# A change to a kernel

A Trainium2 kernel in Tile for eight cores. Each change is traced through the code before it is run; then its result is given, and at the end why.

## The inputs

From the reference program:

~~~python
D_MODEL = 1024
BATCH = 1
SEQ = 512
DEPTH = 2
HEAD_DIM = 64
MIX_WIDTH = D_MODEL
N_HEADS_TOTAL = MIX_WIDTH // HEAD_DIM
N_HEADS_DIFF = N_HEADS_TOTAL // 4
N_HEADS_DIL = (N_HEADS_TOTAL - N_HEADS_DIFF) // 2
N_HEADS_NA = N_HEADS_TOTAL - N_HEADS_DIFF - N_HEADS_DIL
DIFF_QK_DIM = HEAD_DIM // 2
DIL_PATTERNS = ((128, 1), (512, 4), (2048, 16))
GRID_W = 64
NA_KH = 8
NA_KW = 16
D_FF = 2816
CONV_W = 3
ROPE_THETA = 10000.0
Q_BLOCK = 128
EPS = 1e-6
NEG = -1e30
kernel_name = "hybrid_diff_dilated_neighborhood_encoder"
_drawn_inputs = setup_float32
def setup_float32(seed: int = 0) -> dict:
    key = jax.random.key(0)
    ks = jax.random.split(key, 16)
    D = D_MODEL
    def nrm(k, shape, s):
        return jax.random.normal(k, shape, jnp.float32) * s
    return {
        "x": nrm(ks[0], (BATCH, SEQ, D), 1.0),
        "c": nrm(ks[1], (BATCH, D), 1.0),
        "w_ada": nrm(ks[2], (DEPTH, D, 6 * D), 0.5 * D ** -0.5),
        "b_ada": nrm(ks[3], (DEPTH, 6 * D), 0.02),
        "g_attn": 1.0 + nrm(ks[4], (DEPTH, D), 0.02),
        "w_in": nrm(ks[5], (DEPTH, D, 3 * MIX_WIDTH), D ** -0.5),
        "diff_lambda": nrm(ks[6], (DEPTH, 4, DIFF_QK_DIM), 0.1),
        "diff_subln": 1.0 + nrm(ks[7], (DEPTH, HEAD_DIM), 0.02),
        "na_rpb": nrm(ks[8], (DEPTH, N_HEADS_NA, 2 * NA_KH - 1, 2 * NA_KW - 1), 0.1),
        "w_out": nrm(ks[9], (DEPTH, MIX_WIDTH, D), MIX_WIDTH ** -0.5),
        "g_ffn": 1.0 + nrm(ks[10], (DEPTH, D), 0.02),
        "w_up": nrm(ks[11], (DEPTH, D, 2 * D_FF), D ** -0.5),
        "conv_w": nrm(ks[12], (DEPTH, CONV_W, D_FF), CONV_W ** -0.5),
        "conv_b": nrm(ks[13], (DEPTH, D_FF), 0.02),
        "w_down": nrm(ks[14], (DEPTH, D_FF, D), D_FF ** -0.5),
        "g_final": 1.0 + nrm(ks[15], (D,), 0.02),
    }
def setup_float32(seed=0):
    import zlib
    import numpy as np
    out = dict(_drawn_inputs(seed))
    spreads = {}
    factors = {'g_attn': 8.0,
     'diff_lambda': 8.0,
     'diff_subln': 8.0,
     'na_rpb': 8.0,
     'g_ffn': 6.884,
     'conv_b': 8.0,
     'g_final': 2.849}
    for name, (base, spread) in spreads.items():
        noise = np.random.default_rng([zlib.crc32(name.encode()), seed]).standard_normal(out[name].shape)
        drawn = base * np.exp(spread * noise) if base else spread * noise
        out[name] = __import__('jax').numpy.asarray(drawn.astype(out[name].dtype))
    for name, factor in factors.items():
        out[name] = (out[name] * factor).astype(out[name].dtype)
    return out
def setup_inputs():
    return {k: jnp.asarray(v).astype(jnp.bfloat16) for k, v in setup_float32(0).items()}
~~~

## The kernel

This version passes the check below. Parts that the changes do not touch are left out, as marked.

~~~python
import math
import numpy as np
import concourse.bass as bass
from concourse import mybir
BF = mybir.dt.bfloat16
F16 = mybir.dt.float16
F32 = mybir.dt.float32
ALU = mybir.AluOpType
ACT = mybir.ActivationFunctionType
AX = mybir.AxisListType
NEG = -1e30
GROUPS = [list(range(8))]
EPS = 1e-6
FL = 1088
P_B = ((0, 256), (256, 512))
P_D = ((0, 240), (240, 384), (384, 512))
F_CUTS = (((0, 120), (120, 240)), ((240, 312), (312, 384)), ((384, 512),))
WARM = {"x": 5}
def input_shard_spec():
    ax = ("core_a", "core_b", "hbm")
    return {
        "w_out": (None, None, ax),
        "w_down": (None, ax, None),
        "conv_w": (None, None, ax),
        "conv_b": (None, ax),
        "g_attn": (None, ax),
        "g_ffn": (None, ax),
        "g_final": (ax,),
    }
def _bf(a):
    import ml_dtypes
    return np.ascontiguousarray(a).astype(ml_dtypes.bfloat16)
# ... lines 33 to 77 left out
def kernel(tc, ins, outs):
# ... lines 79 to 91 left out
    with contextlib.ExitStack() as st:
# ... lines 93 to 96 left out
        scr = [nc.dram_tensor(f"toep{l}", (2, 8, FL), BF, kind="Internal") for l in range(2)]
        def T(shape, dt, name, tag=None):
            return wp.tile(shape, dt, name=name, tag=tag or name)
        def W(shape, dt, tag, bufs=None):
            return wk.tile(shape, dt, tag=tag, name=tag, bufs=bufs)
        def mm(tag="mm"):
            return ps.tile([128, 512], F32, tag=tag, name=tag)
        def after(late, early):
            tc.add_manual_dep(late.ins, early.ins.name, mybir.DependencyInfo(mybir.DependencyClass.Sync, mybir.DependencyReason.DATA), reason="keep the DMA queues short for an exchange")
        st.enter_context(tc.manual_schedule(engines={mybir.EngineType.PE, mybir.EngineType.Activation, mybir.EngineType.DVE, mybir.EngineType.SP}))
        wada = [[None] * 6 for l in range(2)]
        def load_ada(l, i, q=sp):
            src = ins["w_ada"][l].rearrange("(p j) (s e f) -> p j s e f", j=8, s=6, e=8)
            wada[l][i] = wp.tile([128, 8, 128], BF, name=f"wada{l}{i}", tag="wada", bufs=10)
            q.dma_start(out=wada[l][i][:], in_=src[:, :, i, bass.ds(pid, 1), :].rearrange("p j e f -> p j (e f)"))
# ... lines 112 to 114 left out
        def load_x(t, q):
            q.dma_start(out=x_n[t][:], in_=ins["x"][0, t * 128:(t + 1) * 128, :])
# ... lines 117 to 129 left out
        dlam = T([128, 2, 128], BF, "dlam")
        pool.dma_start(out=dlam[:], in_=ins["diff_lambda"].rearrange("l a b -> l (a b)").rearrange("(o l) f -> o l f", o=1).to_broadcast([128, 2, 128]))
        subl = T([128, 2, 64], BF, "subl")
        pool.dma_start(out=subl[:], in_=ins["diff_subln"].rearrange("(o l) f -> o l f", o=1).to_broadcast([128, 2, 64]))
        pool.dma_start(out=vec[14:16], in_=ins["g_ffn"][:, :])
        pool.dma_start(out=vec[16:17], in_=ins["g_final"].rearrange("(a f) -> a f", a=1))
        cvec = T([8, 352], BF, "cvec")
        pool.dma_start(out=cvec[0:6], in_=ins["conv_w"].rearrange("l j f -> (l j) f"))
        pool.dma_start(out=cvec[6:8], in_=ins["conv_b"][:, :])
        CHS = ((0, 128), (128, 128), (256, 96))
        win = [T([128, 8, 384], BF, f"win{l}") for l in range(2)]
        def load_win(l, which=(2, 3, 0, 1, 4, 5), gate=None):
            src = ins["w_in"][l].rearrange("(r p) f -> p r f", p=128)
            qa, qb = 64 * pid, 64 * pid + 768 * hiB
            offs = (qa + 1792 * hiA, 768 + qb, 256 + qa + 1920 * hiA, 1152 + qb, 512 + qa + 2048 * hiA, 1536 + qb)
            for i in which:
                o = nc.s_assert_within(offs[i], 0, 3008, skip_runtime_bounds_check_because="pid is in range(8), so every head offset lies in w_in")
                d = sp.dma_start(out=win[l][:, :, 64 * i:64 * i + 64], in_=src[:, :, bass.ds(o, 64)])
                if gate is not None:
                    after(d, gate)
                    gate = None
# ... lines 151 to 156 left out
        def scr_toep(l):
            s = scr[l]
            for dst, h0, n in ((s[1, 6:8], 0, 2), (s[0, 4:8], 2, 4)):
                sp.dma_start(
                    out=dst[:, 49:49 + 15 * 64].rearrange("h (a b) -> h a b", a=15)[:, :, 0:31],
                    in_=ins["na_rpb"][l, h0:h0 + n])
        def load_toep(l):
            for sl in range(2):
                row = scr[l][sl, bass.ds(pid, 1), :]
                sp.dma_start(out=toep[l][:, sl], in_=bass.AP(row.tensor, row.offset + 1, [[1, 128], [1, 896]]))
# ... lines 167 to 206 left out
        wide = T([128, 512], F16, "wide")
        pool.memset(wide[:], 1.0)
        def warm(n):
            if n:
                w = mm()
                for i in range(n):
                    pe.matmul(w[:], lhsT=ones_h[:], rhs=wide[:], start=True, stop=True)
# ... lines 214 to 219 left out
        csf = T([128, 8], F32, "csf")
        dve.scalar_tensor_tensor(csf[:], th[:], 1.0, cf[:], ALU.add, ALU.mult)
        dve.tensor_copy(cs[:, 0], csf[:])
        dve.tensor_tensor(cs[:, 1], csf[:], cs[:, 0], ALU.subtract)
# ... lines 224 to 227 left out
        def vec_cols():
            p = pt.tile([128, 4, 128], BF, tag="tp", name="tpv")
            pe.transpose(p[:, 0, 0:14], vec[0:14], idb[0:14, 0:14])
            dve.tensor_copy(vc[:, 0:14], p[:, 0, 0:14])
        xT = T([128, 8, 512], BF, "xT")
        ms0, rcol0, rms0 = T([128, 4], F32, "ms0"), T([128, 4], F32, "rcol0"), T([128, 4], F32, "rms0")
        def x_sq(t):
            xsq = W([128, 1024], BF, "t1")
            act.activation(xsq[:], x_n[t][:], ACT.Square, accum_out=ms0[:, t:t + 1])
        def x_tr(t):
            p = pt.tile([128, 8, 128], BF, tag="tp", name="tpx")
            for r in range(8):
                pe.transpose(p[:, r], x_n[t][:, 128 * r:128 * r + 128], idb[:])
            if t == 3:
                act.activation(xT[:, 0:4, 128 * t:128 * t + 128], p[:, 0:4], ACT.Copy)
                dve.tensor_copy(xT[:, 4:8, 128 * t:128 * t + 128], p[:, 4:8])
            else:
                dve.tensor_copy(xT[:, :, 128 * t:128 * t + 128], p[:])
        mod = [T([128, 6], F32, f"mod{l}") for l in range(2)]
        gsc = [T([128, 2], F32, f"gsc{l}") for l in range(2)]
        def ada(l, c0, c1, before=None, a=None):
            a = mm() if a is None else a
            if before:
                before()
            n = c1 - c0
            for i in range(c1 - 1, c0 - 1, -1):
                for j in range(8):
                    pe.matmul(a[:, 2 * (i - c0):2 * (i - c0) + 2], lhsT=wada[l][i][:, j], rhs=cs[:, :, j], start=j == 0, stop=j == 7)
            return a
        def ada_post(l, c0, c1, a):
            n = c1 - c0
            s2 = W([128, 6], F32, "ada2", 2)
            av = a[:, 0:2 * n].rearrange("p (n t) -> p n t", t=2)
            dve.tensor_tensor(s2[:, 0:n], av[:, :, 0], vc[:, 6 * l + c0:6 * l + c1], ALU.add)
            dve.tensor_tensor(mod[l][:, c0:c1], av[:, :, 1], s2[:, 0:n], ALU.add)
            for i in (1, 4):
                if c0 <= i < c1:
                    k = 0 if i == 1 else 1
                    dve.scalar_tensor_tensor(gsc[l][:, k:k + 1], mod[l][:, i:i + 1], 1.0, vc[:, 12 + 2 * k + l:13 + 2 * k + l], ALU.add, ALU.mult)
        def gather(dst, src, pat, stream):
            with tc.collective(replica_groups=GROUPS, shared_outs=[d[:] for d in dst], sems=len(dst), stream=stream) as cc:
                for d, s, p_, sem in zip(dst, src, pat, cc.sems):
                    n = cc.remote_dma_broadcast_einops(d[:], s[:], remote_sem=sem, repeat=p_)
                    cc.wait_inc(sem, n, acquire=[d[:]])
        AG = "R p f -> S p R f"
# ... lines 273 to 275 left out
        m0, m0g = T([128, 2], F32, "m0"), T([128, 8, 2], F32, "m0g")
        dve.tensor_copy(m0[:, 0:1], gsc[0][:, 0:1])
        m0i = dve.tensor_copy(m0[:, 1:2], mod[0][:, 0:1])
        gather([m0g], [m0], [AG], "s0")
        load_later(m0i)
# ... lines 281 to 289 left out
        rot16 = T([128, 128], F16, "rot16")
        warm(WARM["x"])
        dve.tensor_scalar(ms0[:], ms0[:], 1.0 / 1024, EPS, ALU.mult, ALU.add)
        pool.tensor_tensor(rcol0[:], ms0[:], mhalf[:, 0:4], ALU.pow)
        def x_norms2(rp0):
            dve.tensor_tensor(rms0[:], ms0[:], rcol0[:], ALU.mult)
            for t in range(4):
                dg_ = W([128, 128], F32, "dg32", 4)
                dve.tensor_scalar(dg_[:], ident[:], rcol0[:, t:t + 1], None, ALU.mult)
                pe.matmul(rp0[:, 128 * t:128 * t + 128], lhsT=ones_f[:], rhs=dg_[:], start=True, stop=True)
                dve.tensor_scalar(drms0[:, t], id16[:], rms0[:, t:t + 1], None, ALU.mult)
            dve.tensor_copy(rot16[:], rotT)
        def x_norms3(rp0):
            act.activation(rstd0[:], rp0[:], ACT.Copy)
            pool.tensor_tensor(cosr[:], cosT, rstd0[:], ALU.mult)
            pool.tensor_tensor(sinr[:], sinT, rstd0[:], ALU.mult)
        lamn, gv = T([128, 2], F32, "lamn"), T([128, 2, 64], F32, "gv")
        isd = mskT[:, 3:4]
        mexp = T([128, 1], F32, "mexp")
        cwc = T([128, 3, 8], F32, "cwc")
        pool.memset(cwc[:], 0.0)
        wsum = T([128, 2, 3], F32, "wsum")
        cdd = [T([128, 9, 128], F16, f"cd{l}") for l in range(2)]
        def conv_diag(l):
            for k in range(3):
                for j in range(3):
                    pool.tensor_scalar(cdd[l][:, 3 * k + j, :], id16[:], cwc[:, k, 3 * l + j:3 * l + j + 1], None, ALU.mult)
        X = T([128, 512], F32, "X")
        def small_consts():
            p = pt.tile([128, 4, 128], BF, tag="tp", name="tpv2")
# ... lines 320 to 326 left out
            for l in range(2):
                dve.tensor_reduce(wsum[:, l], cwc[:, :, 3 * l:3 * l + 3], AX.X, ALU.add)
            for l in range(2):
                lam_init = 0.8 - 0.6 * math.exp(-0.3 * l)
                pr = W([128, 2, 32], F32, "lpr")
                pool.tensor_tensor(pr[:, 0], dlam[:, l, 0:32], dlam[:, l, 32:64], ALU.mult)
                pool.tensor_tensor(pr[:, 1], dlam[:, l, 64:96], dlam[:, l, 96:128], ALU.mult)
                sm = W([128, 2], F32, "lsm")
                dve.tensor_reduce(sm[:], pr[:], AX.X, ALU.add)
                ex = W([128, 2], F32, "lex")
                act.activation(ex[:], sm[:], ACT.Exp)
                df = W([128, 1], F32, "ldf")
                dve.scalar_tensor_tensor(df[:], ex[:, 1:2], -lam_init, ex[:, 0:1], ALU.add, ALU.subtract)
                dve.tensor_tensor(lamn[:, l:l + 1], df[:], isd, ALU.mult)
                g1 = W([128, 64], F32, "lg1")
                pool.tensor_scalar(g1[:], subl[:, l], 1.0 - lam_init, -1.0, ALU.mult, ALU.add)
                pool.tensor_scalar(gv[:, l], g1[:], isd, 1.0, ALU.mult, ALU.add)
        def x_own():
            p = pt.tile([128, 4, 128], BF, tag="tp", name="tpo")
            for t in range(4):
                pe.transpose(p[:, t], xo[:, t], idb[:])
            act.activation(X[:], p[:].rearrange("p a b -> p (a b)"), ACT.Copy)
        shf, shg = T([128, 8, 1], F16, "shf"), T([128, 8, 2], F16, "shg")
        def send_shifts(l):
            if l == 0:
                shs = T([128, 1], F16, "shs0")
                dve.tensor_copy(shs[:], mod[0][:, 3:4])
                gather([shf], [shs], [AG], "s0")
            else:
                shs = T([128, 2], F16, "shs1")
                dve.tensor_copy(shs[:], mod[1][:, 0:4:3])
                gather([shg], [shs], [AG], "s0")
        def ffn_bias(l):
            bgu = T([128, 2, 3], F32, f"bgu{l}")
            cb = T([128, 3], F32, f"cb{l}")
            g = T([128, 3, 514], F16, f"g{l}", "g")
            pool.memset(bgu[:], 0.0)
            b = mm()
            for s in range(2):
                for k, (o, n) in enumerate(CHS):
                    for r in range(8):
                        pe.matmul(b[0:n, 3 * s + k:3 * s + k + 1], lhsT=wup[l][:, r, s, o:o + n], rhs=(shg[:, r, 1:2] if l else shf[:, r]), start=r == 0, stop=r == 7)
                yield
            bv_ = b[:, 0:6].rearrange("p (s k) -> p s k", s=2)
# ... lines 371 to 374 left out
            dve.tensor_tensor(cb[:], wsum[:, l], bgu[:, 0], ALU.mult)
            dve.tensor_tensor(cb[:], cb[:], cwc[:, :, 6 + l], ALU.add)
            yield bgu, cb, cdd[l], g
        def qkv_bias(l, sh):
            b = mm()
            for r in range(8):
                pe.matmul(b[:, 0:384], lhsT=sh(r).to_broadcast([128, 128]), rhs=win[l][:, r], start=r == 0, stop=r == 7)
            o = T([128, 384], F16, f"bqkv{l}", "bqkv")
            act.activation(o[:], b[:, 0:384], ACT.Copy)
            return o
        def rope0_mul(q):
            t1, t2 = W([128, 512], F32, "t1"), W([128, 512], F32, "t2")
            dve.tensor_tensor(t1[:], q[:], cosr[:], ALU.mult)
            dve.tensor_tensor(t2[:], q[:], sinr[:], ALU.mult)
            return t1, t2
        def rope0_mm(tt, dst, s0, s1):
            pe.matmul(dst[:, s0:s1], lhsT=ident[:], rhs=tt[0][:, s0:s1], start=True, stop=False)
            pe.matmul(dst[:, s0:s1], lhsT=rotT, rhs=tt[1][:, s0:s1], start=False, stop=True)
        def vt(l, vq, rb, s0, s1):
            dve.tensor_tensor(vT[:, s0:s1], vq[:, s0:s1], rb, ALU.mult)
        def v_tiles(v):
            tp = pt.tile([128, 4, 128], F16, tag="tp", name="tpvt")
            for k in range(4):
                pe.transpose(tp[:, k], vT[:, 128 * k:128 * k + 128], id16[:])
            act.activation(v[:], tp[:], ACT.Copy)
        class Attn:
            def __init__(self, l, kst, qs, v, oT, bv=None):
                self.bv = bv
                self.l, self.kst, self.qs, self.v, self.oT = l, kst, qs, v, oT
                self.s, self.e, self.nm, self.sm, self.rc, self.x = {}, {}, {}, {}, {}, {}
            def S(self, t, u):
                sl = slice(128 * t, 128 * t + 128)
                bo = 384 - 128 * t
                s = self.s[t, u] = mm()
                slot = 0 if u < 2 else 1
                if u != 1:
                    pe.matmul(s[:], lhsT=anti[:], rhs=toep[self.l][:, slot, bo:bo + 512], start=True, stop=False)
                pe.matmul(s[:], lhsT=self.qs[u][:, sl], rhs=self.kst[slot][:], start=u == 1, stop=True)
            def M(self, t, u):
                if u == 0:
                    self.nm[t] = W([128, 3], F32, "nm", 4)
                    self.sm[t] = W([128, 3], F32, "sm", 4)
                dve.tensor_reduce(self.nm[t][:, u:u + 1], self.s[t, u][:], AX.X, ALU.max, negate=True)
            def E(self, t, u):
                e = self.e[t, u] = W([128, 512], F16, "e", 7)
                act.activation(e[:], self.s[t, u][:], ACT.Exp, bias=self.nm[t][:, u:u + 1], accum_out=self.sm[t][:, u:u + 1])
            def prep(self, t):
                rc = self.rc[t] = W([128, 3], F32, "rc", 4)
                dve.reciprocal(rc[:], self.sm[t][:])
                d0, d1 = W([128, 128], F16, "d0", 3), W([128, 128], F16, "d1", 3)
                dve.tensor_scalar(d0[:], id16[:], rc[:, 0:1], None, ALU.mult)
                dve.tensor_scalar(d1[:], id16[:], rc[:, 1:2], lamn[:, self.l:self.l + 1], ALU.mult, ALU.mult)
                self.x[t, "d"] = d0, d1
            def TB(self, t):
                tb = self.x[t, "tb"] = pt.tile([128, 4, 128], F16, tag="tp", name="tpb")
                for k in range(4):
                    pe.transpose(tb[:, k], self.e[t, 2][:, 128 * k:128 * k + 128], id16[:])
            def TA(self, t):
                ta = self.x[t, "ta"] = pt.tile([128, 4, 128], F32, tag="tp", name="tpa")
                d0, d1 = self.x[t, "d"]
                for k in range(4):
                    ks = slice(128 * k, 128 * k + 128)
                    pe.matmul(ta[:, k], lhsT=self.e[t, 0][:, ks], rhs=d0[:], start=True, stop=False)
                    pe.matmul(ta[:, k], lhsT=self.e[t, 1][:, ks], rhs=d1[:], start=False, stop=True)
            def pB(self, t):
                p = self.x[t, "pB"] = W([128, 4, 128], F16, "pT", 4)
                dve.tensor_copy(p[:], self.x[t, "tb"][:])
            def pA(self, t):
                p = self.x[t, "pA"] = W([128, 4, 128], F16, "pT", 4)
                act.activation(p[:], self.x[t, "ta"][:], ACT.Copy)
            def PV(self, t):
                o = self.x[t, "o"] = mm()
                for s, pT in ((1, self.x[t, "pB"]), (0, self.x[t, "pA"])):
                    for k in range(4):
                        pe.matmul(o[:, 64 * s:64 * s + 64], lhsT=pT[:, k], rhs=self.v[:, k, 64 * s:64 * s + 64], start=k == 0, stop=k == 3 and not (self.bv and s == 0))
                if self.bv:
                    pe.matmul(o[:, 0:64], lhsT=id16[:], rhs=self.bv[0][:], start=False, stop=True)
            def c1a(self, t):
                o = self.x[t, "o"]
                o16 = self.x[t, "o16"] = W([128, 128], F16, "o16", 3)
                sq = W([128, 64], F32, "osq", 2)
                ss = self.x[t, "ss"] = W([128, 1], F32, "oss", 3)
                act.activation(sq[:], o[:, 0:64], ACT.Square, accum_out=ss[:])
            def c1b(self, t):
                o, o16 = self.x[t, "o"], self.x[t, "o16"]
                f1 = self.x[t, "f1"] = W([128, 1], F32, "f1", 3)
                dve.tensor_scalar(f1[:], self.x[t, "ss"][:], 1.0 / 64, EPS, ALU.mult, ALU.add)
                pool.tensor_tensor(f1[:], f1[:], mexp[:], ALU.pow)
                if self.bv:
                    dve.scalar_tensor_tensor(o16[:, 64:128], o[:, 64:128], self.rc[t][:, 2:3], self.bv[1], ALU.mult, ALU.add)
                else:
                    dve.tensor_scalar(o16[:, 64:128], o[:, 64:128], self.rc[t][:, 2:3], None, ALU.mult)
            def c2a(self, t):
                o, o16 = self.x[t, "o"], self.x[t, "o16"]
                dve.scalar_tensor_tensor(o16[:, 0:64], o[:, 0:64], self.x[t, "f1"][:], gv[:, self.l], ALU.mult, ALU.mult)
            def c2b(self, t):
                tp = self.x[t, "tp"] = self.x[t, "o"][:, 256:320].bitcast(F16)
                pe.transpose(tp, self.x[t, "o16"][:], id16[:])
            def c2c(self, t):
                act.activation(self.oT[t // 2][:, 128 * (t % 2):128 * (t % 2) + 128], self.x[t, "tp"], ACT.Copy)
            def it(self, t, mid=None, scores=True, hook=None):
                if t < 3:
                    self.S(t + 1, 0)
                if scores:
                    self.M(t, 0)
                    self.E(t, 0)
                if t >= 2:
                    self.c1b(t - 2)
                if t >= 1:
                    self.prep(t - 1)
                    self.TB(t - 1)
                if t >= 2:
                    self.c2a(t - 2)
                    self.c2b(t - 2)
                if t >= 1:
                    self.TA(t - 1)
                if scores:
                    self.M(t, 1)
                if t >= 2:
                    self.c2c(t - 2)
                if mid:
                    mid()
                if scores:
                    self.E(t, 1)
                if hook:
                    hook()
                if t < 3:
                    self.S(t + 1, 1)
                if t >= 1:
                    self.pA(t - 1)
                    self.pB(t - 1)
                if scores:
                    self.M(t, 2)
                if t >= 1:
                    self.PV(t - 1)
                if scores:
                    self.E(t, 2)
                if t >= 1:
                    self.c1a(t - 1)
                if t < 3:
                    self.S(t + 1, 2)
        def norm_send(l, kind, s0, s1, stream):
            n = s1 - s0
            nt = (n + 127) // 128
            nm = f"{l}{kind}{s0}"
            gi = 0 if kind == "a" else 1
            y = T([128, n], F16, "y" + nm, f"y{kind}{s0}")
            dve.tensor_scalar(y[:], X[:, s0:s1], gsc[l][:, gi:gi + 1], None, ALU.mult)
            yg, sg = T([128, 8, n], F16, "yg" + nm, f"yg{s0}" if kind == "f" else {0: "wl", 240: "dg0", 384: "x_n2"}[s0]), T([128, 8, nt], F32, "sg" + nm, f"sg{kind}{s0}")
            gather([yg], [y], [AG], stream)
            sq = W([128, 272], BF, "xsq1")
            act.activation(sq[:, 0:n], X[:, s0:s1], ACT.Square)
            def stats():
                q = mm()
                s_ = T([128, nt], F32, "ss" + nm, f"ss{kind}{s0}")
                nf = n // 128
                if n % 128:
                    pool.memset(s_[:], 1.0)
                for j in range(nt):
                    m = min(128, n - 128 * j)
                    pe.matmul(q[0:m, j:j + 1], lhsT=sq[:, 128 * j:128 * j + m], rhs=ones_b[:, 0:1], start=True, stop=True)
                dve.tensor_scalar(s_[:, 0:nf], q[:, 0:nf], EPS / 8, None, ALU.add)
                if n % 128:
                    dve.tensor_scalar(s_[0:n % 128, nf:nt], q[0:n % 128, nf:nt], EPS / 8, None, ALU.add)
                gather([sg], [s_], [AG], stream + "s")
            return yg, sg, stats
        def norm_red(sg, n):
            nt = (n + 127) // 128
            ms, rc = W([128, 4], F32, "msr", 3), W([128, 4], F32, "rcs", 3)
            dve.tensor_reduce(ms[:, 0:nt], sg[:].rearrange("p r t -> p t r"), AX.X, ALU.add)
            pool.tensor_tensor(rc[:, 0:nt], ms[:, 0:nt], mhalf[:, 0:nt], ALU.pow)
            return ms, rc, nt
        def norm_diag(mr):
            ms, rc, nt = mr
            dg_ = W([128, 2, 128], F16, "dg16", 3)
            for j in range(nt):
                dve.tensor_scalar(dg_[:, j], id16[:], rc[:, j:j + 1], None, ALU.mult)
            return dg_
        def norm_diag_act(mr):
            ms, rc, nt = mr
            dg_ = W([128, 2, 128], F16, "dg16", 3)
            for j in range(nt):
                act.activation(dg_[:, j], id16[:], ACT.Copy, scale=rc[:, j:j + 1])
            return dg_
        def rope_bias():
            p = mm()
            for i in range(2):
                pe.matmul(p[:, i:i + 1], lhsT=bb1[:, 128 * i:128 * i + 128], rhs=id16[:, 0:1], start=True, stop=True)
            bc = T([128, 2], F16, "bc")
            dve.tensor_copy(bc[:], p[:, 0:2])
            yield
            p2 = mm()
            pe.matmul(p2[:, 0:2], lhsT=rot16[:], rhs=bc[:], start=True, stop=True)
            bc2 = T([128, 4], F32, "bc2")
            dve.tensor_copy(bc2[:, 0:2], p[:, 0:2])
            dve.tensor_copy(bc2[:, 2:4], p2[:, 0:2])
            o = T([128, 2, 512], F16, "ropb", "sinr")
            yield
            for i in range(2):
                t_ = W([128, 512], F16, "t1")
                dve.tensor_scalar(t_[:], sinT, bc2[:, 2 + i:3 + i], None, ALU.mult)
                dve.scalar_tensor_tensor(o[:, i], cosT, bc2[:, i:i + 1], t_[:], ALU.mult, ALU.add)
                yield
            b2 = T([128, 64], F16, "bvA")
            dve.scalar_tensor_tensor(b2[:], bb1[:, 256:320], lamn[:, 1:2], bb1[:, 256:320], ALU.mult, ALU.add)
            yield o, b2
        def norm_rows(dg_, n):
            b = mm()
            for j in range(0, n, 128):
                m = min(128, n - j)
                pe.matmul(b[:, j:j + m], lhsT=ones_h[:], rhs=dg_[:, j // 128, 0:m], start=True, stop=True)
            rb = W([128, 272], F32, "rb", 2)
            act.activation(rb[:, 0:n], b[:, 0:n], ACT.Copy)
            return rb
        def finish_send(i, s0, s1, cuts, stream):
            n = s1 - s0
            nt = len(cuts)
            m = cuts[0][1] - cuts[0][0]
            xq = W([128, 272], BF, "xsq1")
            act.activation(xq[:, 0:n], xfin[:, s0:s1], ACT.Square)
            q, q2 = mm(), mm()
            fs32 = T([128, nt, 65], F32, f"fs{i}")
            fs = fs32[:].bitcast(F16)
            for k, (a, b) in enumerate(cuts):
                pe.matmul(q[0:m, 128 * k:128 * k + 128], lhsT=xfin[:, a:b], rhs=gdiag[:], start=True, stop=True)
            for k, (a, b) in enumerate(cuts):
                pe.matmul(q2[0:m, k:k + 1], lhsT=xq[:, a - s0:b - s0], rhs=ones_b[:, 0:1], start=True, stop=True)
            dve.tensor_copy(fs[0:m, :, 0:128], q[0:m, 0:128 * nt].rearrange("p (t f) -> p t f", t=nt))
            dve.tensor_scalar(fs32[0:m, :, 64], q2[0:m, 0:nt], EPS / 8, None, ALU.add)
            fg32 = T([128, 8, nt * 65], F32, f"fg{i}", ("yg0", "yg256", "x_n3")[i])
            mx = m
            gather([fg32[0:mx]], [fs32[0:mx].rearrange("p a b -> p (a b)")], [AG], stream)
            return fg32, nt, cuts, mx
        otn = iter(range(5))
        def finish_recv(st_):
            fg32, nt, cuts, mx = st_
            fv = fg32[:].rearrange("p r (t f) -> p r t f", t=nt)
            fh = fg32[:].bitcast(F16).rearrange("p r (t f) -> p r t f", t=nt)
            rf, ssf = W([128, 3], F32, "rf", 2), W([128, 3], F32, "ssf", 2)
            dve.tensor_reduce(ssf[0:mx, 0:nt], fv[0:mx, :, :, 64].rearrange("p r t -> p t r"), AX.X, ALU.add)
            pool.tensor_tensor(rf[0:mx, 0:nt], ssf[0:mx, 0:nt], mhalf[0:mx, 0:nt], ALU.pow)
            for k, (a, b) in enumerate(cuts):
                ot = T([128, 8, 128], BF, f"ot{a}", ("wl", "dg0", "wh", "xT", "og0")[next(otn)])
                dve.tensor_scalar(ot[0:mx], fh[0:mx, :, k, 0:128], rf[0:mx, k:k + 1], None, ALU.mult)
                e = 1 if k and a < cuts[k - 1][1] else 0
                (sp, act)[k % 2].dma_start(out=outs[0][0, a + e:b, :], in_=ot[e:mx].rearrange("p r f -> p (r f)"))
        gdiag = T([128, 128], F16, "gdiag")
        xfin = T([128, 512], F16, "xfin", "vT")
        pend = None
        vT = T([128, 512], F16, "vT")
        for l in range(2):
            v = T([128, 4, 128], F16, f"v{l}", "v")
            qs = [T([128, 512], F16, f"qs{l}{u}", f"qs{u}") for u in range(3)]
            if l == 0:
# ... lines 629 to 632 left out
                def w_split(i):
                    cs_ = slice(128 * i, 128 * i + 128)
                    for r in range(8):
                        if r == 0 and i == 1:
                            dve.tensor_scalar(wh[:, r, cs_], win[0][:, r, cs_], m0g[:, r, 0:1], None, ALU.mult)
                        else:
                            act.activation(wh[:, r, cs_], win[0][:, r, cs_], ACT.Copy, scale=m0g[:, r, 0:1])
                        if i < 2:
                            dve.scalar_tensor_tensor(wl[:, r, cs_], win[0][:, r, cs_], m0g[:, r, 0:1], wh[:, r, cs_], ALU.mult, ALU.subtract)
                def proj_w(i, q, r0, r1):
                    for r in range(r0, r1):
                        pe.matmul(q[:], lhsT=wh[:, r, 128 * i:128 * i + 128], rhs=xT[:, r], start=r == 0, stop=False)
                        if i < 2:
                            pe.matmul(q[:], lhsT=wl[:, r, 128 * i:128 * i + 128], rhs=xT[:, r], start=False, stop=False)
                def proj_b(i, q):
                    pe.matmul(q[:], lhsT=bb[:, 128 * i:128 * i + 128], rhs=drms0[:].rearrange("p a b -> p (a b)"), start=False, stop=True)
                kst = [T([128, 512], F16, f"kst{l}{s}", f"kst{s}") for s in range(2)]
                def q_piece(s0, s1):
                    for u in range(3):
                        a_, b_ = (slice(0, 64), slice(64, 128)) if u < 2 else (slice(64, 128), slice(0, 64))
                        act.activation(qs[u][a_, s0:s1], qr[a_, s0:s1], ACT.Copy, scale=mskT[a_, u:u + 1])
                        dve.tensor_copy(qs[u][b_, s0:s1], qs[u][a_, s0:s1])
# ... lines 655 to 670 left out
                rope0_mm(tk, kr, 0, 512)
                dve.tensor_tensor(toep[0][:], toep[0][:], cmT[:], ALU.add)
                w_split(2)
                tq = rope0_mul(qp)
                rope0_mm(tq, qr, *P_B[0])
                act.activation(kst[0][0:64], kr[0:64], ACT.Copy)
                act.activation(kst[1][64:128], kr[64:128], ACT.Copy)
                dve.tensor_tensor(kst[0][64:128], kr[0:64], kst[0][0:64], ALU.subtract)
                dve.tensor_tensor(kst[1][0:64], kr[64:128], kst[1][64:128], ALU.subtract)
                q_piece(*P_B[0])
                vp = mm()
                proj_w(2, vp, 0, 5)
                def v_rest():
                    proj_w(2, vp, 5, 8)
                    proj_b(2, vp)
                    conv_diag(0)
            else:
# ... lines 688 to 690 left out
                def qkv_mm(p, which, r0=0, r1=8):
                    s0, s1 = P_D[p]
                    for i in which:
                        for r in range(r0, r1):
                            pe.matmul(pq[i][:, s0:s1], lhsT=win[1][:, r, 128 * i:128 * i + 128], rhs=pend[p][0][:, r], start=r == 0, stop=r == 7)
                def rows(b, o, dg_, n):
                    for j in range(0, n, 128):
                        m = min(128, n - j)
                        pe.matmul(b[:, o + j:o + j + m], lhsT=ones_h[:], rhs=dg_[:, j // 128, 0:m], start=True, stop=True)
                def rope_mul(i, s0, s1):
                    n = s1 - s0
                    t1, t2 = W([128, 512], F16, "t1"), W([128, 512], F16, "t2")
                    dve.tensor_tensor(t1[:, 0:n], pq[i][:, s0:s1], cosT[:, s0:s1], ALU.mult)
                    dve.tensor_tensor(t2[:, 0:n], pq[i][:, s0:s1], sinT[:, s0:s1], ALU.mult)
                    return t1, t2
                def rope_mm(tt, n):
                    kr = pt.tile([128, 512], F32, tag="tp", name="tpkr")
                    pe.matmul(kr[:, 0:n], lhsT=id16[:], rhs=tt[0][:, 0:n], start=True, stop=False)
                    pe.matmul(kr[:, 0:n], lhsT=rot16[:], rhs=tt[1][:, 0:n], start=False, stop=True)
                    return kr
                rbL = T([128, 512], F32, "rbL", "cosr")
                def kq_ev(i, kr, s0, s1):
                    n = s1 - s0
                    qt = W([128, 272], F16, "qt", 2)
                    dve.tensor_tensor(qt[:, 0:n], kr[:, 0:n], rbL[:, s0:s1], ALU.mult)
                    dst = k16[:, s0:s1] if i else qt[:, 0:n]
                    return qt, dve.tensor_tensor(dst, qt[:, 0:n], rbk[:, i, s0:s1], ALU.add)
                def q_sel(qt, s0, s1, on_act):
                    n = s1 - s0
                    for u in range(3):
                        if on_act:
                            act.activation(qs[u][:, s0:s1], qt[:, 0:n], ACT.Copy, scale=mskT[:, u:u + 1])
                        else:
                            dve.tensor_scalar(qs[u][:, s0:s1], qt[:, 0:n], mskT[:, u:u + 1], None, ALU.mult)
                def v_mm(p, r0, r1):
                    s0, s1 = P_D[p]
                    for r in range(r0, r1):
                        pe.matmul(pq[2][:, s0:s1], lhsT=win[1][:, r, 256:384], rhs=pend[p][0][:, r], start=r == 0, stop=r == 7)
                i0 = norm_red(pend[0][1], 240)
                qa1 = absorb_mm(1, dg1)
                pend[1] = absorb_up(1, qa1)
                qkv_mm(0, (1,))
                pend[1][2]()
                n0 = norm_diag_act(i0)
                qa2 = absorb_mm(2, dg2)
                pend[2] = absorb_up(2, qa2)
                b0 = mm()
                rows(b0, 0, n0, 240)
                act.activation(rbL[:, 0:240], b0[:, 0:240], ACT.Copy)
                tk = rope_mul(1, 0, 240)
                qkv_mm(0, (0,))
                krk = rope_mm(tk, 240)
                pend[2][2]()
                i1 = norm_red(pend[1][1], 144)
                tq = rope_mul(0, 0, 240)
                qkv_mm(1, (1,))
                krq = rope_mm(tq, 240)
                n1 = norm_diag_act(i1)
                kq_ev(1, krk, 0, 240)
                qkv_mm(2, (1,))
                i2 = norm_red(pend[2][1], 128)
                b1 = mm()
                rows(b1, 0, n1, 144)
                tk = rope_mul(1, 240, 512)
                n2 = norm_diag_act(i2)
                krk = rope_mm(tk, 272)
                rows(b1, 144, n2, 128)
                act.activation(rbL[:, 240:512], b1[:, 0:272], ACT.Copy)
                qt, _ = kq_ev(0, krq, 0, 240)
                q_sel(qt, 0, 240, True)
                qkv_mm(1, (0,))
                v_mm(0, 0, 8)
                _, kgate = kq_ev(1, krk, 240, 512)
                load_rest(1, kgate)
            oT = [T([128, 256], F16, f"oT{l}{h}", f"oT{h}") for h in range(2)]
            og = [None, None]
            yc = [None, None]
            def send_o(h):
                og[h] = T([128, 8, 256], F16, f"og{l}{h}", f"og{h}")
                gather([og[h]], [oT[h]], [AG], f"b{h}")
            def out_proj(h):
                s0, s1 = P_B[h]
                q = mm()
                for r in range(8):
                    pe.matmul(q[:, 0:256], lhsT=wout[l][:, r], rhs=og[h][:, r], start=r == 0, stop=r == 7)
                dve.scalar_tensor_tensor(X[:, s0:s1], q[:, 0:256], mod[l][:, 2:3], X[:, s0:s1], ALU.mult, ALU.add)
                yc[h] = norm_send(l, "f", s0, s1, f"c{h}")
            u = T([128, 3, 512], F16, f"u{l}", "u")
            a = T([128, 3, 512], F16, f"a{l}", "a")
            def up_mm(h, ks, ss=(0, 1)):
                s0, s1 = P_B[h]
                yg = yc[h][0]
                qq = []
                for k in ks:
                    o, m = CHS[k]
                    for s in ss:
                        q = mm()
                        for r in range(8):
                            pe.matmul(q[0:m, 0:256], lhsT=wup[l][:, r, s, o:o + m], rhs=yg[:, r], start=r == 0, stop=r == 7)
                        qq.append((q, k, s))
                return qq
            def up_ev(h, qq, rb, only=(0, 1)):
                s0, s1 = P_B[h]
                for q, k, s in qq:
                    if s not in only:
                        continue
                    m = CHS[k][1]
                    dst = g[0:m, k, 1 + s0:1 + s1] if s == 0 else u[0:m, k, s0:s1]
                    dve.tensor_tensor(dst, q[0:m, 0:256], rb[0:m, 0:256], ALU.mult)
            zz = {}
            def glu_a(h, k):
                d0, d1 = P_D[h]
                nd = d1 - d0
                m = CHS[k][1]
                z = mm()
                for j in range(3):
                    pe.matmul(z[0:m, 0:nd], lhsT=cd[0:m, 3 * k + j, 0:m], rhs=g[0:m, k, d0 + j:d1 + j], start=j == 0, stop=j == 2)
                t_ = W([128, 240], F32, "tz", 4)
                act.activation(t_[0:m, 0:nd], z[0:m, 0:nd], ACT.Tanh, bias=cb[0:m, k:k + 1])
                zc = W([128, 240], F32, "zc", 4)
                act.activation(zc[0:m, 0:nd], z[0:m, 0:nd], ACT.Identity, bias=cb[0:m, k:k + 1])
                zz[h, k] = t_, zc
            def glu_b(h, k):
                d0, d1 = P_D[h]
                nd = d1 - d0
                m = CHS[k][1]
                t_, zc = zz[h, k]
                dve.scalar_tensor_tensor(t_[0:m, 0:nd], t_[0:m, 0:nd], 1.0, zc[0:m, 0:nd], ALU.add, ALU.mult)
                dve.scalar_tensor_tensor(a[0:m, k, d0:d1], u[0:m, k, d0:d1], bgu[0:m, 1, k:k + 1], t_[0:m, 0:nd], ALU.add, ALU.mult)
            def down(h, acts=(1, 3, 5, 7)):
                d0, d1 = P_D[h]
                nd = d1 - d0
                dp = T([128, 8, nd], F16, f"dp{l}{h}", ("wl", "wh", "x_n0")[h])
                for j in range(8):
                    q = mm()
                    for k, (o, m) in enumerate(CHS):
                        pe.matmul(q[:, 0:nd], lhsT=wdn[l][0:m, k, 128 * j:128 * j + 128], rhs=a[0:m, k, d0:d1], start=k == 0, stop=k == 2)
                    if j in acts:
                        act.activation(dp[:, j], q[:, 0:nd], ACT.Copy)
                    else:
                        dve.tensor_copy(dp[:, j], q[:, 0:nd])
                dg = T([128, 8, nd], F16, f"dg{l}{h}", ("dg0", "xT", "x_n1")[h])
                with tc.collective(replica_groups=GROUPS, shared_outs=[dg[:]], sems=1, stream=f"d{h}") as cc:
                    (sem,) = cc.sems
                    k = cc.remote_dma_broadcast_einops(dg[:], dp[:], remote_sem=sem, rearrange="R p S f -> S p R f")
                    cc.wait_inc(sem, k, acquire=[dg[:]])
                return dg
            def absorb_mm(h, dg):
                d0, d1 = P_D[h]
                nd = d1 - d0
                q = mm()
                for r in range(8):
                    pe.matmul(q[:, 0:nd], lhsT=id16[:], rhs=dg[:, r], start=r == 0, stop=r == 7)
                return q
            def absorb_up(h, q, l=l):
                d0, d1 = P_D[h]
                nd = d1 - d0
                dve.scalar_tensor_tensor((xfin if l else X)[:, d0:d1], q[:, 0:nd], mod[l][:, 5:6], X[:, d0:d1], ALU.mult, ALU.add)
                if l == 0:
                    return norm_send(1, "a", d0, d1, f"a{h}")
                return finish_send(h, d0, d1, F_CUTS[h], f"f{h}")
            at = Attn(l, kst, qs, v, oT, (bvA, bb1[:, 320:384]) if l else None)
            for u_ in range(3):
                at.S(0, u_)
            if l == 0:
                at.S(1, 0)
                rope0_mm(tq, qr, *P_B[1])
                at.M(0, 0)
                at.E(0, 0)
                at.M(0, 1)
                at.E(0, 1)
                am = ada(0, 2, 6, a=pt.tile([128, 512], F32, tag="tp", name="tpam"))
                at.S(1, 1)
                at.M(0, 2)
                at.E(0, 2)
                at.M(1, 0)
                at.E(1, 0)
                at.M(1, 1)
                at.E(1, 1)
                ada_post(0, 2, 6, am)
                send_shifts(0)
                v_rest()
                at.S(1, 2)
                q_piece(*P_B[1])
                vt(0, vp, rstd0[:], 0, 512)
                at.M(1, 2)
                v_tiles(v)
                at.E(1, 2)
                at.it(1, scores=False)
                x_own()
            else:
                qkv_mm(2, (0,))
                at.M(0, 0)
                at.E(0, 0)
                tq = rope_mul(0, 240, 512)
                v_mm(1, 0, 8)
                krq = rope_mm(tq, 272)
                at.M(0, 1)
                at.E(0, 1)
                qt, _ = kq_ev(0, krq, 240, 512)
                q_sel(qt, 240, 512, False)
                v_mm(2, 0, 8)
                at.S(1, 0)
                at.M(0, 2)
                at.S(1, 1)
                at.E(0, 2)
                vt(1, pq[2], rbL[:], 0, 512)
                at.S(1, 2)
                v_tiles(v)
                at.it(1)
            at.it(2)
            warm(1)
            am = []
            def hook3():
                warm(2)
                if l == 0:
                    am.append(ada(1, 0, 6))
            at.it(3, lambda: send_o(0), hook=hook3)
            warm(3)
            if l == 0:
                ada_post(1, 0, 6, am[0])
                send_shifts(1)
            at.c1b(2)
            at.prep(3)
            at.TB(3)
            warm(2)
            at.c2a(2)
            at.c2b(2)
            at.TA(3)
            at.c2c(2)
            at.pB(3)
            at.pA(3)
            warm(1)
            out_proj(0)
            at.PV(3)
            at.c1a(3)
            at.c1b(3)
            fb = ffn_bias(l)
            if l == 0:
                bb1 = qkv_bias(1, lambda r: shg[:, r, 0:1])
            else:
                warm(5)
            yc[0][2]()
            at.c2a(3)
            next(fb)
            at.c2b(3)
            at.c2c(3)
            send_o(1)
            if l == 0:
                rbg = rope_bias()
                next(rbg)
            next(fb)
            bgu, cb, cd, g = next(fb)
            warm(3)
            if l == 0:
                next(rbg)
                conv_diag(1)
            else:
                dve.tensor_scalar(gdiag[:], id16[:], vc[:, 16:17], None, ALU.mult)
            q0 = up_mm(0, (0,))
            dg_ = norm_diag(norm_red(yc[0][1], 256))
            rb = norm_rows(dg_, 256)
            up_ev(0, q0, rb)
            if l == 0:
                next(rbg)
            q1 = up_mm(0, (1,))
            out_proj(1)
            up_ev(0, q1, rb)
            if l == 0:
                next(rbg)
            glu_a(0, 0)
            q2 = up_mm(0, (2,))
            yc[1][2]()
            glu_b(0, 0)
            up_ev(0, q2, rb)
            if l == 0:
                rbk, bvA = next(rbg)
            glu_a(0, 1)
            glu_a(0, 2)
            q0 = up_mm(1, (0,))
            glu_b(0, 1)
            glu_b(0, 2)
            if l == 0:
                dve.tensor_tensor(toep[1][:], toep[1][:], cmT[:], ALU.add)
            dg_ = norm_diag(norm_red(yc[1][1], 256))
            dg0 = down(0)
            rb = norm_rows(dg_, 256)
            up_ev(1, q0, rb)
            q1 = up_mm(1, (1,))
            glu_a(1, 0)
            up_ev(1, q1, rb)
            glu_b(1, 0)
            q2 = up_mm(1, (2,), (0,))
            glu_a(1, 1)
            up_ev(1, q2, rb)
            q2 = up_mm(1, (2,), (1,))
            glu_b(1, 1)
            glu_a(1, 2)
            up_ev(1, q2, rb)
            qa0 = absorb_mm(0, dg0)
            glu_b(1, 2)
            for k in range(3):
                glu_a(2, k)
            if l == 0:
                r0 = absorb_up(0, qa0)
            dg1 = down(1, range(8))
            glu_b(2, 0)
            glu_b(2, 1)
            glu_b(2, 2)
            if l == 0:
                r0[2]()
            dg2 = down(2)
            if l:
                r0 = absorb_up(0, qa0)
            if l == 0:
                pend = [r0, None, None]
            else:
                f1_ = absorb_up(1, absorb_mm(1, dg1))
                f2_ = absorb_up(2, absorb_mm(2, dg2))
# ... lines 1010 to 1013 left out
~~~

## The check

Each version is built for the chip and then run in the instruction-level simulator with its race detector on. The run must end, and the outputs must be finite and agree with the reference within bounds. A version can fail by a data race, a semaphore race, a deadlock, NaN or inf, wrong values, a read of memory that it has not written, or a refusal by the build. The simulator fills memory that was never written with NaN and refuses most reads of bytes that still belong to an earlier tile. Tile gives a tile its slot at its first write; tiles of one tag take their slots in the order in which the code first writes them, while other ready work may be reordered; a deadlock over slots is found when the kernel is built. The race detector takes semaphore waits and drains, with what follows from them, as order. Queue order serves between TensorE's matmuls and transposes, except in the row-tile case below; on another engine it does not order a compute instruction's write after an earlier compute instruction's read, whatever the distance. It also counts as data races, when nothing orders them, two engines on one PSUM bank and 32-partition quadrant, reads included; two matmuls from different row tiles of one tiling mode into one bank and quadrant; and two Pool instructions in which different Q7 cores both read or both write the same 16 partitions, the cores being counted from each operand's start partition. A wait on an engine's compute instruction covers its earlier compute instructions. Most reads of SBUF or PSUM bytes last written under another tensor's name are refused, padding included.

## Change 1, to the kernel above

~~~diff
--- before.py
+++ after.py
@@ -513,15 +513,25 @@
                     self.c1a(t - 1)
                 if t < 3:
                     self.S(t + 1, 2)
-        def norm_send(l, kind, s0, s1, stream):
+        gX = T([128, 512], F32, "gX")
+        gm = T([128, 4], F32, "gm")
+        def pre_y(l, kind, s0=0, s1=512):
+            gi = 0 if kind == "a" else 1
+            mi = 2 if kind == "f" else 5
+            ml = l if kind == "f" else l - 1
+            if s0 == 0:
+                pool.tensor_tensor(gm[:, 2 * l + gi - 1:2 * l + gi], gsc[l][:, gi:gi + 1], mod[ml][:, mi:mi + 1], ALU.mult)
+            pool.tensor_scalar(gX[:, s0:s1], X[:, s0:s1], gsc[l][:, gi:gi + 1], None, ALU.mult)
+        def norm_send(l, kind, s0, s1, stream, q, mcol):
             n = s1 - s0
             nt = (n + 127) // 128
             nm = f"{l}{kind}{s0}"
             gi = 0 if kind == "a" else 1
             y = T([128, n], F16, "y" + nm, f"y{kind}{s0}")
-            dve.tensor_scalar(y[:], X[:, s0:s1], gsc[l][:, gi:gi + 1], None, ALU.mult)
+            dve.scalar_tensor_tensor(y[:], q[:, 0:n], gm[:, 2 * l + gi - 1:2 * l + gi], gX[:, s0:s1], ALU.mult, ALU.add)
             yg, sg = T([128, 8, n], F16, "yg" + nm, f"yg{s0}" if kind == "f" else {0: "wl", 240: "dg0", 384: "x_n2"}[s0]), T([128, 8, nt], F32, "sg" + nm, f"sg{kind}{s0}")
             gather([yg], [y], [AG], stream)
+            dve.scalar_tensor_tensor(X[:, s0:s1], q[:, 0:n], mcol, X[:, s0:s1], ALU.mult, ALU.add)
             sq = W([128, 272], BF, "xsq1")
             act.activation(sq[:, 0:n], X[:, s0:s1], ACT.Square)
             def stats():
@@ -768,13 +778,16 @@
             def send_o(h):
                 og[h] = T([128, 8, 256], F16, f"og{l}{h}", f"og{h}")
                 gather([og[h]], [oT[h]], [AG], f"b{h}")
-            def out_proj(h):
-                s0, s1 = P_B[h]
+            def out_mm(h):
                 q = mm()
                 for r in range(8):
                     pe.matmul(q[:, 0:256], lhsT=wout[l][:, r], rhs=og[h][:, r], start=r == 0, stop=r == 7)
-                dve.scalar_tensor_tensor(X[:, s0:s1], q[:, 0:256], mod[l][:, 2:3], X[:, s0:s1], ALU.mult, ALU.add)
-                yc[h] = norm_send(l, "f", s0, s1, f"c{h}")
+                return q
+            def out_ev(h, q):
+                s0, s1 = P_B[h]
+                yc[h] = norm_send(l, "f", s0, s1, f"c{h}", q, mod[l][:, 2:3])
+                if l == 0:
+                    pre_y(1, "a", s0, s1)
             u = T([128, 3, 512], F16, f"u{l}", "u")
             a = T([128, 3, 512], F16, f"a{l}", "a")
             def up_mm(h, ks, ss=(0, 1)):
@@ -845,9 +858,9 @@
             def absorb_up(h, q, l=l):
                 d0, d1 = P_D[h]
                 nd = d1 - d0
-                dve.scalar_tensor_tensor((xfin if l else X)[:, d0:d1], q[:, 0:nd], mod[l][:, 5:6], X[:, d0:d1], ALU.mult, ALU.add)
                 if l == 0:
-                    return norm_send(1, "a", d0, d1, f"a{h}")
+                    return norm_send(1, "a", d0, d1, f"a{h}", q, mod[0][:, 5:6])
+                dve.scalar_tensor_tensor(xfin[:, d0:d1], q[:, 0:nd], mod[l][:, 5:6], X[:, d0:d1], ALU.mult, ALU.add)
                 return finish_send(h, d0, d1, F_CUTS[h], f"f{h}")
             at = Attn(l, kst, qs, v, oT, (bvA, bb1[:, 320:384]) if l else None)
             for u_ in range(3):
@@ -878,6 +891,7 @@
                 at.E(1, 2)
                 at.it(1, scores=False)
                 x_own()
+                pre_y(0, "f")
             else:
                 qkv_mm(2, (0,))
                 at.M(0, 0)
@@ -897,6 +911,7 @@
                 vt(1, pq[2], rbL[:], 0, 512)
                 at.S(1, 2)
                 v_tiles(v)
+                pre_y(1, "f")
                 at.it(1)
             at.it(2)
             warm(1)
@@ -906,22 +921,21 @@
                 if l == 0:
                     am.append(ada(1, 0, 6))
             at.it(3, lambda: send_o(0), hook=hook3)
-            warm(3)
-            if l == 0:
-                ada_post(1, 0, 6, am[0])
-                send_shifts(1)
             at.c1b(2)
             at.prep(3)
             at.TB(3)
-            warm(2)
+            oq = out_mm(0)
             at.c2a(2)
-            at.c2b(2)
             at.TA(3)
-            at.c2c(2)
             at.pB(3)
             at.pA(3)
+            at.c2b(2)
+            at.c2c(2)
+            out_ev(0, oq)
+            if l == 0:
+                ada_post(1, 0, 6, am[0])
+                send_shifts(1)
             warm(1)
-            out_proj(0)
             at.PV(3)
             at.c1a(3)
             at.c1b(3)
@@ -954,7 +968,7 @@
             if l == 0:
                 next(rbg)
             q1 = up_mm(0, (1,))
-            out_proj(1)
+            out_ev(1, out_mm(1))
             up_ev(0, q1, rb)
             if l == 0:
                 next(rbg)
~~~

### Trace

1. The hunks, in the diff's order.
 - Hunk 1: new SBUF tiles `gX` ([128,512] F32) and `gm` ([128,4] F32), each with its own tag. New `pre_y` writes them on Pool from `gsc`, `mod` and `X`. `norm_send` takes `q` (PSUM, tag `mm`) and `mcol`, forms `y` from `q`, `gm` and `gX`, and updates `X` after the gather call.
 - Hunk 2: `out_proj` splits into `out_mm` (matmuls into one `mm` tile) and `out_ev` (`norm_send`, then `pre_y(1, "a", s0, s1)` when l is 0).
 - Hunk 3: `absorb_up` passes `q` and `mod[0][:, 5:6]` to `norm_send`; layer 1 still writes `xfin`.
 - Hunks 4 and 5: `pre_y(0, "f")` after `x_own()`, and `pre_y(1, "f")` before `at.it(1)` in layer 1.
 - Hunk 6: `out_mm(0)` comes early, two `warm` calls go, `c2b(2)` and `c2c(2)` move after `pA(3)`, `out_ev(0, oq)` follows, and `ada_post(1, 0, 6, am[0])` with `send_shifts(1)` moves behind it.
 - Hunk 7: `out_ev(1, out_mm(1))` in place of `out_proj(1)`.

2. Is the new algebra the old value? The old code set X' = X + q·m, then y = X'·g. The new code gives y = q·(g·m) + X·g. `gm` columns follow `2 * l + gi - 1`: (0,"f") gives 0, (1,"a") gives 1, (1,"f") gives 2. `norm_send` uses the same expression. Column −1 would need (0,"a"), which no printed call uses. For "f", `ml = l` and `mi = 2`, matching `mod[l][:, 2:3]`. For "a", `ml = 0` and `mi = 5`, matching `mod[0][:, 5:6]`. The algebra agrees, up to rounding.

3. Are the operands legal? `pre_y` runs on Pool with `gm`, `gX`, `gsc`, `mod` and `X`, all SBUF tiles from `T`. The Trainium skill's PSUM page forbids PSUM to GpSimd, and none of these is PSUM. The new DVE instructions read one PSUM tensor `q`, one SBUF tensor and one [128,1] scalar, so the limit of one PSUM tensor input holds. All start at partition 0. Shapes are `q[:, 0:n]` against `gX[:, s0:s1]`, with n = 256, 240, 144 or 128. No refusal here.

4. Are `X` and `gX` ranges covered? For layer 0 "f", `pre_y(0, "f")` writes columns 0–511 after `x_own()` writes `X`. It reads `gsc[0][:, 1:2]` and `mod[0][:, 2:3]`. Both come from `ada_post(0, 2, 6, am)`: i = 4 lies in 2..5 and writes k = 1. That call is coded before `x_own()`, so the sources are written.
 - `out_ev(0)` uses columns 0–255 of `gX`, updates the same columns of `X`, and then overwrites those columns of `gX`. `out_ev(1)` does 256–511.
 - `absorb_up` later cuts at 240 and 384. Cut (240, 384) crosses 256, but both `pre_y` calls are coded before `absorb_up(0, qa0)`. The range coverage holds.
 - Overwriting `gX` after the DVE reads crosses engines; Tile tracks these accesses and orders them.

5. Who writes `gsc[1]` and `mod[1]` before each new read? The writer is in `ada_post`: `dve.scalar_tensor_tensor(gsc[l][:, k:k + 1], mod[l][:, i:i + 1], ...)`. For l = 1, the only printed call is `ada_post(1, 0, 6, am[0])`. It needs the matmul result of `am.append(ada(1, 0, 6))` in `hook3`, so no earlier value can exist in the printed flow.
 Trip l = 0, new order at the tail of attention:
 - `at.it(3, lambda: send_o(0), hook=hook3)` fills `am[0]` in PSUM.
 - `oq = out_mm(0)`, then the attention steps.
 - `out_ev(0, oq)` calls `norm_send(0, "f", 0, 256, ...)`, then `pre_y(1, "a", 0, 256)`.
 - Only then comes `ada_post(1, 0, 6, am[0])`.

 Inside that `pre_y`, kind "a" gives gi = 0 and ml = 0. Since s0 is 0, the first instruction is `pool.tensor_tensor(gm[:, 1:2], gsc[1][:, 0:1], mod[0][:, 5:6], ALU.mult)`. The second is `pool.tensor_scalar(gX[:, 0:256], X[:, 0:256], gsc[1][:, 0:1], None, ALU.mult)`. Both read `gsc[1][:, 0:1]`, whose first write is coded later.

6. Could scheduling repair that order? Pool is outside `manual_schedule(engines={PE, Activation, DVE, SP})`, so Pool work may be reordered. Dependencies, however, follow the order in which the code traces accesses. A read traced before the write becomes a write-after-read edge, which makes the `ada_post` write wait for the Pool reads. Moving the Pool instructions behind the write would break that edge. The reads therefore meet the tile before any write on every schedule.

7. Could an earlier line fill `gsc[1]`? It is declared `T([128, 2], F32, f"gsc{l}")` with tag `gsc1`, and no memset of it is printed. `small_consts` and `load_later` are partly left out. The printed code gives `gsc[1]` its value from `mod[1]`, which depends on `ada(1, 0, 6)` in `hook3`, and the original order put `ada_post` before any use. Nothing printed fills it earlier. The read is of never-written memory under that name.

8. What follows from the read? The bytes hold NaN in the simulator. `gm[:, 1:2]` and `gX[:, 0:256]` would carry NaN into `y` of `norm_send(1, "a", 0, 240)`. The second call, `pre_y(1, "a", 256, 512)`, is coded after `ada_post`, so its half would be valid, but `gm` column 1 is not recomputed because `s0` is 256. The unwritten read itself comes before any NaN output.

9. Layer 1's `pre_y(1, "f")` stands after `absorb_up(1, qa1)` and `absorb_up(2, qa2)`, so all of `X` is updated. `gsc[1][:, 1:2]` and `mod[1][:, 2:3]` are written by then. This call closes.

10. Do the longer-lived `mm` tiles block? `am[0]` now stays live across the `mm` tile of `PV(2)` and across `oq`. `c2b(2)` and `c2c(2)` use `o` of t = 2 and are coded before `out_ev(0, oq)`. The next `mm` first write, in `warm(1)`, follows `ada_post`. Three tiles are thus held at once, and nothing further is requested before the first is read. Earlier score tiles were consumed by `E(3, 2)`. The pool's `bufs` line is left out, but earlier code holds more: `am`-free stretches keep `S(1,0)`, `S(1,1)` and layer 0's `S(0,*)` together. No cycle is visible.

11. Does moving `out_mm(0)` ahead of `TA(3)` form a cycle? It waits on the gather of `og[0]`, sent from `oT[0]` in `it(3)`. `oT[0]` needs t = 0 and 1, whose `c2c` calls are coded at t = 2 and t = 3, with `c2c(1)` before `mid()`. That send does not need `TA(3)` or `c2b(2)`, so no cycle arises.

12. SBUF growth is 2 KiB plus 16 bytes per partition before padding; the total cannot be formed because many tiles are left out.

13. Weighing: the certain fault is `pre_y(1, "a", 0, 256)` reading `gsc[1][:, 0:1]` ahead of its only printed writer, `ada_post(1, 0, 6, am[0])`. It happens on every schedule. No race or slot cycle is found before it. If the simulator merely lets the bytes through, the same fault would surface as NaN. The forecast is a failure by a read of memory that was never written.

Verdict before the run: it reads memory that it has not written, or goes out of bounds (chance of passing: 3 in 100).

### Result

The version read memory that it had not written, or went out of bounds.

~~~text
concourse.bass_interp.WorkerFailure: Worker process crashed during simulation: 1 (exit code 1), 2 (exit code 1), 3 (exit code 1), 4 (exit code 1), 5 (exit code 1), 6 (exit code 1), 7 (exit code 1), 8 (exit code 1)
Worker 1 raised RuntimeError: Attempt to read data for sbuf tensor gsc1_182 (id: 45) accessed memory that's uninitialized
(The other workers' errors are in this exception's `raised`, and on stderr.)
~~~

## Trying a fix

Step 5 found this fault: the tensor gsc1_182 in worker 1's message is `gsc[1]`, read by `pre_y(1, "a", 0, 256)` before `ada_post(1, 0, 6, am[0])`. A repair must trace `ada_post` before `out_ev(0, oq)`; `send_shifts(1)` can stay behind it. No other printed `pre_y` call has this slip.

~~~diff
--- before.py
+++ after.py
@@ -932,7 +932,8 @@
             at.c2b(2)
             at.c2c(2)
+            if l == 0:
+                ada_post(1, 0, 6, am[0])
             out_ev(0, oq)
             if l == 0:
-                ada_post(1, 0, 6, am[0])
                 send_shifts(1)
             warm(1)
~~~

`gsc[1]` is now written before `pre_y(1, "a", 0, 256)` reads it, and `gm` column 1 gets its value in that call. The accumulator `am[0]` is released before `oq`, so the PSUM count does not grow. The build already went through, so space fits. The risk left is a race or slot cycle, hidden by the early stop, from the moved `out_mm(0)` and `c2b(2)`; none shows in the printed lines. Chance of passing: 87 in 100.

The patched version passed the check.

The run confirms that `ada_post(1, 0, 6, am[0])` traced ahead of `out_ev(0, oq)` cures the fault; the patched version was not run on a chip. It gives up one part of the reordering: the four DVE instructions of `ada_post` again stand before the first half's `y`, while `send_shifts(1)` stays behind. Any place after `at.it(3, ...)` and before `out_ev(0, oq)` would serve `ada_post`, such as its old one before `at.c1b(2)`. Two sentences of the try need correction. Moving `ada_post` ahead of `out_ev(0, oq)` is not the only repair: the call `pre_y(1, "a", 0, 256)` could instead be taken out of `out_ev` and coded after `ada_post`. And the early stop could not have hidden a slot cycle of change 1, because a deadlock over slots is found when the kernel is built, and that build went through.

## Why change 1 failed

The deciding rule comes from the check's description and from the code's order: for most reads, these two on Pool included, the bytes read must be written before, and a write traced after a read can only be made to wait for it. Before the change, `ada_post(1, 0, 6, am[0])` stood before `at.c1b(2)`, and the printed reads of `gsc[1]` came later, in `norm_send`. A chip would be harmed too (not run): Pool would multiply stale SBUF bytes into `gm` and into half of `gX`, and so into layer 1's `y`.

The trace in hindsight. Step 5 decided it, by placing both Pool reads before their writer; step 6 showed that scheduling cannot repair the order.

Step 10 is false in one detail: it says that earlier code keeps `S(1,0)`, `S(1,1)` and `S(0,*)` together, but `at.S(1, 1)` is coded after `at.E(0, 0)` and `at.E(0, 1)`, the last reads of two of those tiles. The three `S(0,*)` tiles, `S(1,0)` and `vp` are still five `mm` tiles held at once, so its comparison stands.

Step 7 is false in a detail too: it calls `load_later` partly left out, but only its call is printed. The first result settles step 7's doubt: no left-out line wrote those bytes before the read. The pool depth in step 10 and the space in step 12 rested on left-out lines; the pass of the patched version shows that both suffice with `ada_post` moved up.

To carry over. When a change adds or moves up a read of a tile, or moves down the block that computes it, find the first writer of the bytes read, for each layer index, and check that it is coded before the new read, the first loop trip included.
